# A change to a kernel

A Trainium2 kernel in Tile. Each change is traced through the code before it is run; then its result is given, and at the end why.

## The inputs

From the reference program:

~~~python
D_MODEL = 1024
BATCH = 1
SEQ = 512
DEPTH = 2
GRID_W = 64
EPS = 1e-6
S5_WIDTH = D_MODEL // 2
S5_GROUP = 16
S5_GROUPS = S5_WIDTH // S5_GROUP
S5_STATE = 64
S5_MAX_RE = -1e-4
HEAD_DIM = 64
N_Q_HEADS = (D_MODEL // 2) // HEAD_DIM
N_KV_HEADS = 2
Q_PER_KV = N_Q_HEADS // N_KV_HEADS
ATTN_WIDTH = N_Q_HEADS * HEAD_DIM
KV_WIDTH = N_KV_HEADS * HEAD_DIM
ROPE_AXIS_DIM = HEAD_DIM // 2
ROPE_FREQS = ROPE_AXIS_DIM // 2
ROPE_BASE = 10000.0
Q_BLOCK = 128
HYB_IN = S5_WIDTH + ATTN_WIDTH + 2 * KV_WIDTH
HYB_OUT = S5_WIDTH + ATTN_WIDTH
LRU_WIDTH = D_MODEL
LRU_HEADS = 16
LRU_BLOCK = LRU_WIDTH // LRU_HEADS
CONV_WIDTH = 4
CONV_LEFT = 2
LRU_C = 8.0
D_FF = 4 * D_MODEL
N_EVEN = (DEPTH + 1) // 2
N_ODD = DEPTH // 2
kernel_name = "hybrid_s5_gqa_rglru_encoder"
~~~

The reference program's inputs, by name, type and shape:

~~~text
x: float32 [1, 512, 1024]
c: float32 [1, 1024]
norm_w: float32 [2, 2, 1024]
ada_w: float32 [2, 1024, 6144]
ada_b: float32 [2, 6144]
mlp_w1: float32 [2, 1024, 4096]
mlp_w2: float32 [2, 4096, 1024]
final_norm_w: float32 [1024]
hyb_w_in: float32 [1, 1024, 1280]
s5_lam_re: float32 [1, 2, 32, 64]
s5_lam_im: float32 [1, 2, 32, 64]
s5_log_dt: float32 [1, 2, 32]
s5_b_re: float32 [1, 2, 32, 64, 16]
s5_b_im: float32 [1, 2, 32, 64, 16]
s5_c_re: float32 [1, 2, 32, 16, 64]
s5_c_im: float32 [1, 2, 32, 16, 64]
s5_d: float32 [1, 512]
s5_glu_w: float32 [1, 512, 512]
s5_glu_b: float32 [1, 512]
attn_q_norm: float32 [1, 64]
attn_k_norm: float32 [1, 64]
hyb_w_out: float32 [1, 1024, 1024]
rec_w_in: float32 [1, 1024, 2048]
rec_conv_w: float32 [1, 4, 1024]
rec_conv_b: float32 [1, 1024]
rec_ra_w: float32 [1, 2, 16, 64, 64]
rec_ra_b: float32 [1, 2, 1024]
rec_ix_w: float32 [1, 2, 16, 64, 64]
rec_ix_b: float32 [1, 2, 1024]
rec_lam: float32 [1, 2, 1024]
rec_w_out: float32 [1, 1024, 1024]
~~~

## The kernel

This version passes the check below. Parts that the changes do not touch are left out, as marked.

~~~python
import math
from contextlib import ExitStack
import numpy as np
import concourse.bacc as _bacc
import concourse.bass as bass
import concourse.tile as tile
from concourse import bass_utils, mybir
from concourse._compat import with_exitstack
F32 = mybir.dt.float32
F32R = mybir.dt.float32r
I32 = mybir.dt.int32
AF = mybir.ActivationFunctionType
ALU = mybir.AluOpType
AX = mybir.AxisListType
PSUM = bass.MemoryType.PSUM
P = 128
D = 1024
UNITS = 5
STEPS = ((2, 2),) * 5 + ((2, 1),) + ((0, 0),) * 2
SUMMED = (4, 5)
PREP_V = (2,)
EARLY, FIN = (0, 0, 2), (3, 4)
HK_HYB = ((12, 6), (16, 7))
HK_MLP = ((11, 6), (11, 6))
HK_RG = ((10, 5), (12, 6))
HK_OUT = ((7, 5), (1, 1))
MAGIC = 12582912.0
EPS = 1e-6
_COLS = {}
def _layout():
    off = 0
    for name, n in (
        ("c", 8), ("nw", 32), ("ab", 96), ("fnw", 8), ("glub", 4), ("cw", 32), ("cb", 8),
        ("rab", 16), ("ixb", 16), ("lam", 16), ("s5d", 16), ("lr", 32), ("li", 32), ("ldt", 32),
        ("qn", 64), ("kn", 64), ("qns", 64), ("kns", 64),
    ):
        _COLS[name] = (off, n)
        off += n
    return off
NCOL = _layout()
_CONST = {"ident": (0, 128), "cos": (128, 256), "sin": (384, 256), "dmask": (640, 64), "tmask": (704, 4), "kidx": (708, 64)}
NCONST = 772
LINE = 128
ROUNDED = ("hyb", "att", "s5", "out", "mlp")
XP = 640
class Kern:
    def __init__(self, ctx, tc):
        self.ctx = ctx
        self.tc = tc
        self.nc = tc.nc
        self.uid = 0
        self.pt = {}
        self.rounded = []
        self.hold = self.sel = None
        self.hooks = []
    def pool(self, ctx, name, bufs=1, **kw):
        pool = ctx.enter_context(self.tc.tile_pool(name=name, bufs=bufs, reuse_waits="tile", **kw))
        if name in ROUNDED:
            self.rounded.append(pool)
        return pool
    def nm(self, s):
        self.uid += 1
        return f"{s}_{self.uid}"
    def tl(self, pool, tag, shape, dt=F32, bufs=None):
        kw = {} if bufs is None else {"bufs": bufs}
        n = math.prod(shape[1:])
        full = -(-n // LINE) * LINE
        if full == n or not any(pool is q for q in self.rounded):
            return pool.tile(shape, dt, tag=tag, name=self.nm(tag), **kw)
        t = pool.tile([shape[0], full], dt, tag=tag, name=self.nm(tag), **kw)[:, 0:n]
        return t if len(shape) == 2 else t.rearrange("p (a b) -> p a b", b=shape[2])
    def weights(self, ctx, raw, split, cols=1024, **kw):
        self.hi_eng = self.lo_eng = None
        self.wp = self.pool(ctx, "wp", **kw)
        self.WR, self.WH, self.WC = raw, split, cols
    def banks(self, ctx, **tags):
        pool = self.pool(ctx, "pp", space=PSUM)
        for tag, n in tags.items():
            self.pt[tag] = (pool, n)
    def psum(self, tag="ps"):
        pool, n = self.pt[tag]
        return self.tl(pool, tag, [P, 512], bufs=n)
    def bank(self):
        tag = self.rot[self.ri % len(self.rot)]
        self.ri += 1
        return self.psum(tag)
    def rotate(self, tags):
        self.rot, self.ri = tags, 0
    def setup(self, cols, consts):
        nc, ctx = self.nc, self.ctx
        G, V = nc.gpsimd, nc.vector
# ... lines 92 to 95 left out
        self.hp = self.pool(ctx, "hp")
# ... lines 97 to 100 left out
        ct = self.cp.tile([P, NCOL], F32, tag="cols", name="cols_sb")
        nc.sync.dma_start(ct, cols)
        kt = self.cp.tile([P, NCONST], F32, tag="consts", name="consts_sb")
# ... lines 104 to 108 left out
        self.ones = self.cp.tile([P, 1], F32, tag="ones", name="ones")
        nc.vector.memset(self.ones, 1.0)
        self.quarter = self.cp.tile([P, 1], F32, tag="quarter", name="quarter")
        nc.vector.memset(self.quarter, math.pi / 2)
        self.sel = self.cp.tile([P, 32], F32, tag="sel", name="sel")
        self.glubh = self.cp.tile([P, 4], F32, tag="glubh", name="glubh")
        nc.vector.tensor_scalar(self.glubh, self.col["glub"], 0.5, None, op0=ALU.mult)
    def s5_params(self, sp, tp):
        nc = self.nc
        V = D = nc.vector
        W = 32
        lrin, li, ldt = self.col["lr"], self.col["li"], self.col["ldt"]
        def t(tag, w=W, dt=F32):
            return self.tl(tp, "sm_" + tag, [P, w], dt)
# ... lines 123 to 150 left out
        def reduce(a, n):
            D.tensor_scalar(n, a, 0.15915494309189535, MAGIC, op0=ALU.mult, op1=ALU.add)
            D.tensor_scalar(n, n, MAGIC, None, op0=ALU.subtract)
            for c in (c1, c2, c3):
                D.scalar_tensor_tensor(a, n, -c, a, op0=ALU.mult, op1=ALU.add)
            D.tensor_scalar(a, a, -pi, pi, op0=ALU.max, op1=ALU.min)
        def sincos(co, si, a, n):
            reduce(a, n)
            nc.vector.scalar_tensor_tensor(n, a, -1.0, a, op0=ALU.mult, op1=ALU.min)
            D.tensor_scalar(n, n, math.pi / 2, None, op0=ALU.add)
            nc.scalar.activation(si, a, AF.Sin)
            nc.scalar.activation(co, n, AF.Sin)
# ... lines 163 to 217 left out
            def b4(x):
                return x[:, sl].unsqueeze(2).to_broadcast([P, 16, 4])
# ... lines 220 to 247 left out
    def s5_units(self, sp):
        V = self.nc.gpsimd
        self.s5c, self.s5cd, self.s5u = [], [], {}
        for i in range(UNITS):
            pair = [sp.tile([P, 4, 2, 5, 16], F32, tag=f"s5c{i}{j}", name=f"s5c{i}{j}") for j in range(2)]
            for t in pair:
                V.memset(t.rearrange("p x g s c -> p (x g s c)"), 0.0)
            self.s5c.append(pair)
        self.s5dc = [sp.tile([P, 4, 64], F32, tag=f"s5dc{i}", name=f"s5dc{i}") for i in range(3)]
    def s5_direct(self, sp):
        for i in range(2):
            t = sp.tile([P, 4, 2, 64], F32, tag=f"s5cd{i}", name=f"s5cd{i}")
            self.nc.gpsimd.memset(t.rearrange("p x g n -> p (x g n)"), 0.0)
            self.s5cd.append(t)
    def s5_prep(self, tp, pg, d, bc_dram, eng):
        nc, s5 = self.nc, self.s5
        A = nc.scalar
# ... lines 265 to 269 left out
        def cprod(outr, outi, n, first, second, third, fourth):
            for out, (a1, b1), (a2, b2) in ((outr, first, second), (outi, third, fourth)):
                tmp = self.tl(tp, "s5ptmp", [P, 4, 5, 16], bufs=2)[:, :, 0:n]
                eng.tensor_tensor(out, a1[:, xs].unsqueeze(3).to_broadcast([P, 4, n, 16]),
                                  b1.unsqueeze(2).to_broadcast([P, 4, n, 16]), op=ALU.mult)
                eng.tensor_tensor(tmp, a2[:, xs].unsqueeze(3).to_broadcast([P, 4, n, 16]),
                                  b2.unsqueeze(2).to_broadcast([P, 4, n, 16]), op=ALU.mult)
                eng.tensor_tensor(out, out, tmp, op=ALU.add)
# ... lines 278 to 302 left out
    def s5_phase(self, sp, pg, d, eng):
        er = self.tl(sp, "s5er", [P, 4, 128], bufs=2)
        ei = self.tl(sp, "s5ei", [P, 4, 128], bufs=2)
        c, s = (t[:, d, pg % 2 * 4:pg % 2 * 4 + 4] for t in self.tabs)
        A = self.nc.scalar
        A.copy(er[:, :, 63:127], c)
        A.copy(ei[:, :, 63:127], s)
        A.copy(er[:, :, 0:63], c[:, :, 63:0:-1])
        A.mul(ei[:, :, 0:63], s[:, :, 63:0:-1], -1.0)
        ni = self.tl(sp, "s5ni", [P, 4, 128], bufs=2)
        A.mul(ni[:, :, 0:127], ei[:, :, 0:127], -1.0)
        return er, ei, ni
    def s5_lag(self, tp, pg, mats, d):
        nc = self.nc
        V = nc.vector
# ... lines 318 to 340 left out
    def s5_states(self, sp, pg, d, er, ei, ut):
        nc = self.nc
        V = nc.vector
# ... lines 344 to 372 left out
    def s5_turn(self, pg, d, er, ei, ni, vr, vi, eng, py):
# ... lines 374 to 381 left out
        V = self.nc.vector
# ... lines 383 to 410 left out
    def s5_ut(self, sp, sz):
        nc = self.nc
        ps = self.psum("p5")
        for x in range(4):
            nc.tensor.transpose(ps[:, x * 128:(x + 1) * 128], sz[:, x * 2:x * 2 + 2].rearrange("p g t c -> p (g t c)"), self.ident)
        ut = self.tl(sp, "s5ut", [P, 4, 128], bufs=2)
        nc.scalar.copy(ut.rearrange("p x j -> p (x j)"), ps)
        return ut
    def split(self, hi, lo, src, eng=None, lo_eng=None):
        nc = self.nc
        if eng is nc.gpsimd:
            nc.gpsimd.tensor_scalar(hi, src, 1.0, 0.0, op0=ALU.mult, op1=ALU.add)
        else:
            nc.scalar.copy(hi, src)
        (lo_eng or nc.vector).tensor_tensor(lo, src, hi.bitcast(F32), op=ALU.subtract)
    def wraw(self):
        return self.tl(self.wp, "wr", [P, self.WC], bufs=self.WR)
    def wtile(self, src, pool=None):
        nk, ncol = src.shape[0] // P, src.shape[1]
        n = nk * ncol
        raw = self.wraw()[:, 0:n]
        hi, lo = (self.tl(pool or self.wp, t, [P, self.WC], F32R, bufs=1 if pool else self.WH)[:, 0:n] for t in ("wh", "wl"))
        v = lambda t: t.rearrange("p (a n) -> p a n", a=nk)
        with self.tc.issue_after(self.hold.ins) if self.hold else ExitStack():
            self.wdma = self.nc.sync.dma_start(v(raw), src.rearrange("(a p) n -> p a n", p=P))
        self.split(hi, lo, raw, self.hi_eng, self.lo_eng)
        return v(hi), v(lo)
    def mm3(self, out, wh, wl, xh, xl, first, last):
        mm = self.nc.tensor.matmul
        mm(out, wh, xh, start=first, stop=False)
        mm(out, wh, xl, start=False, stop=False)
        mm(out, wl, xh, start=False, stop=last)
    def manual(self):
        return self.tc.manual_schedule(engines={mybir.EngineType.PE})
    def tick(self):
        if self.hooks:
            self.hooks[0][0] -= 1
            if self.hooks[0][0] <= 0:
                self.hooks.pop(0)[1]()
    def flush(self):
        while self.hooks:
            self.hooks.pop(0)[1]()
    def chunk(self, outs, hi, lo, act, c, kk, tok, first, last, lead=lambda o: True, a0=0):
        mm = self.nc.tensor.matmul
        for o, out in enumerate(outs):
            sl = slice(o * P, (o + 1) * P)
            for a in range(a0, a0 + kk):
                xh, xl = (t[:, tok] for t in act[c * kk + a])
                wh, wl = hi[:, a, sl], lo[:, a, sl]
                mm(out, wh, xh, start=first and a == a0 and lead(o), stop=False, skip_group_check=True)
                mm(out, wh, xl, start=False, stop=False, skip_group_check=True)
                mm(out, wl, xh, start=False, stop=last and a == a0 + kk - 1, skip_group_check=True)
                self.tick()
    def lin_steps(self, ps, w, act, col0, order=None):
        nt = len(ps)
        kk = 8 // nt
        chunks = list(range(len(act) // kk)) if order is None else order
        for i, c in enumerate(chunks):
            hi, lo = self.wtile(w[c * kk * P:(c + 1) * kk * P, col0:col0 + nt * P])
            self.chunk(ps, hi, lo, act, c, kk, slice(0, 512), i == 0, i == len(chunks) - 1)
            yield
    def lin(self, w, act, col0, nt=4, order=None):
        ps = [self.bank() for _ in range(nt)]
        for _ in self.lin_steps(ps, w, act, col0, order):
            pass
        return ps
    def lin_half(self, w, act, col0, nt, order=None, fresh=False):
# ... lines 478 to 480 left out
        for hf in range(2):
# ... lines 482 to 485 left out
            for i, c in enumerate(chunks):
                if hf == 0:
                    ws.append(self.wtile(w[c * kk * P:(c + 1) * kk * P, col0:col0 + nt * P]))
                self.chunk(outs, *ws[i], act, c, kk, slice(hf * 256, hf * 256 + 256), i == 0, i == len(chunks) - 1,
                           lambda o: o % 2 == 0)
            yield outs
    def mm3_tok(self, out, xh, xl, wh, wl, first, last):
        mm = self.nc.tensor.matmul
        mm(out, xh, wh, start=first, stop=False, skip_group_check=True)
        mm(out, xh, wl, start=False, stop=False, skip_group_check=True)
        mm(out, xl, wh, start=False, stop=last, skip_group_check=True)
    def s5_in(self, win, u, half, sz):
        ps = [self.psum(("p5", "ps")[half]) for _ in range(2)]
# ... lines 499 to 510 left out
    def cact(self):
        nc = self.nc
        c = self.col["c"]
        th = self.tl(self.cp, "cth", [P, 8])
        nc.scalar.activation(th, c, AF.Tanh, scale=0.5)
        ca = self.cp.tile([P, 8], F32, tag="cact", name="cact")
        nc.vector.scalar_tensor_tensor(ca, th, 1.0, c, op0=ALU.add, op1=ALU.mult)
        nc.vector.tensor_scalar(ca, ca, 0.5, None, op0=ALU.mult)
        self.ca = ca
        self.mod = {}
    def ada(self, pool, aw, l, q, tag):
        nc = self.nc
        acc = self.tl(pool, "acc", [P, 1024], bufs=1)
        for k in range(8):
            raw = self.wraw()
            nc.sync.dma_start(raw, aw[l, k * 128:(k + 1) * 128, q * 1024:(q + 1) * 1024])
            if k == 0:
                nc.vector.tensor_scalar(acc, raw, self.ca[:, 0:1], None, op0=ALU.mult)
            else:
                nc.vector.scalar_tensor_tensor(acc, raw, self.ca[:, k:k + 1], acc, op0=ALU.mult, op1=ALU.add)
        part = self.tl(pool, "accs", [P, 32], bufs=2)
        for i in range(2):
# ... lines 533 to 535 left out
        ps = self.psum(tag)
        for i in range(4):
            nc.tensor.matmul(ps[i * 32:i * 32 + 32, 0:8], self.sel, part[:, i::4], start=True, stop=True)
        m = self.cp.tile([P, 8], F32, tag=f"mod{l}{q}", name=f"mod{l}{q}")
        o = l * 48 + q * 8
        nc.vector.tensor_tensor(m, ps[:, 0:8], self.col["ab"][:, o:o + 8], op=ALU.add)
        if q in (1, 4):
            o = l * 16 + (q // 3) * 8
            nc.vector.scalar_tensor_tensor(m, m, 1.0, self.col["nw"][:, o:o + 8], op0=ALU.add, op1=ALU.mult)
        self.mod[(l, q)] = m
    def ada_half(self, aw, l, q, half, tag, eng=None, acc=None, raws=None, trn=None):
        nc = self.nc
        acc = self.tl(self.sp, "nacc", [P, 512]) if acc is None else acc()
        c0 = q * 1024 + half * 512
        for k in range(8):
            raw = raws()
            self.adma = nc.scalar.dma_start(raw, aw[l, k * 128:(k + 1) * 128, c0:c0 + 512])
            if k == 0:
                (eng or nc.vector).tensor_scalar(acc, raw, self.ca[:, 0:1], None, op0=ALU.mult)
            elif eng:
                eng.tensor_scalar(raw, raw, self.ca[:, k:k + 1], None, op0=ALU.mult)
                eng.tensor_tensor(acc, acc, raw, op=ALU.add)
            else:
                nc.vector.scalar_tensor_tensor(acc, raw, self.ca[:, k:k + 1], acc, op0=ALU.mult, op1=ALU.add)
        def finish():
            ps = self.psum(tag)
            if trn:
                tr = raws()
                nc.vector.transpose(tr, acc)
                part = trn()
                nc.vector.reduce_sum(part, tr.rearrange("p (a i) -> p a i", i=32), axis=AX.X)
                for i in range(4):
                    nc.tensor.matmul(ps[i * 32:i * 32 + 32, 0:4], self.sel, part[:, i::4], start=True, stop=True)
            else:
                for k in range(4):
                    nc.tensor.matmul(ps[:, k:k + 1], acc[:, k * 128:(k + 1) * 128], self.ones, start=True, stop=True)
            if half == 0:
                self.mod[(l, q)] = self.cp.tile([P, 8], F32, tag=f"mod{l}{q}", name=f"mod{l}{q}")
            m = self.mod[(l, q)][:, half * 4:half * 4 + 4]
            o = l * 48 + q * 8 + half * 4
            nc.vector.tensor_tensor(m, ps[:, 0:4], self.col["ab"][:, o:o + 4], op=ALU.add)
            if q in (1, 4):
                o = l * 16 + (q // 3) * 8 + half * 4
                nc.vector.scalar_tensor_tensor(m, m, 1.0, self.col["nw"][:, o:o + 4], op0=ALU.add, op1=ALU.mult)
        return finish
    def ada_load(self, aw, cb):
        raws = []
        for k in range(8):
            raw = self.tl(self.ap, "actb" if k % 2 else "acta", [P, 2, 256], bufs=8)
            c0 = cb * 256
            self.nc.sync.dma_start(raw, aw[0, k * P:(k + 1) * P, 0:2048].rearrange("p (q n) -> p q n", q=2)[:, :, c0:c0 + 256])
            raws.append(raw)
        return raws
    def ada_block(self, pool, raws, cb, ps, direct=()):
        nc = self.nc
        acc = self.tl(pool, "pexp", [P, 512], bufs=3)
        flat = [raw.rearrange("p q n -> p (q n)") for raw in raws]
        for k in range(8):
            if k in direct:
                for i in range(4):
                    nc.tensor.matmul(ps[:, i:i + 1], flat[k][:, i * P:(i + 1) * P], self.ca[:, k:k + 1],
                                     start=k == direct[0] and i == 0, stop=False, skip_group_check=True)
            elif k == 0:
                nc.vector.tensor_scalar(acc, flat[k], self.ca[:, 0:1], None, op0=ALU.mult)
            else:
                nc.vector.scalar_tensor_tensor(acc, flat[k], self.ca[:, k:k + 1], acc, op0=ALU.mult, op1=ALU.add)
        for i in range(4):
            nc.tensor.matmul(ps[:, i:i + 1], acc[:, i * P:(i + 1) * P], self.ones, start=not direct and i == 0, stop=True, skip_group_check=True)
        m = self.tl(self.cp, f"modb{cb}", [P, 4])
        ab = self.col["ab"].rearrange("p (q n) -> p q n", n=8)[:, 0:2, cb * 2:cb * 2 + 2]
        nc.vector.tensor_tensor(m.rearrange("p (q n) -> p q n", q=2), ps[:, 0:4].rearrange("p (q n) -> p q n", q=2), ab, op=ALU.add)
        nc.vector.scalar_tensor_tensor(m[:, 2:4], m[:, 2:4], 1.0, self.col["nw"][:, cb * 2:cb * 2 + 2], op0=ALU.add, op1=ALU.mult)
        return m
    def rsqrt(self, pool, src, n, div, tag):
        nc = self.nc
        V = nc.vector
        x = self.tl(pool, tag + "x", [P, n])
        y = self.tl(pool, tag + "y", [P, n])
        a = self.tl(pool, tag + "a", [P, n])
        V.tensor_scalar(x, src, 1.0 / div, EPS, op0=ALU.mult, op1=ALU.add)
        nc.scalar.activation(y, x, AF.Sqrt)
        V.reciprocal(y, y)
        V.tensor_tensor(a, y, y, op=ALU.mult)
        V.scalar_tensor_tensor(a, a, -0.5, x, op0=ALU.mult, op1=ALU.mult)
        V.scalar_tensor_tensor(y, a, 1.5, y, op0=ALU.add, op1=ALU.mult)
        return y
    def rstd_bc(self, h, tag):
        nc = self.nc
        acc = self.tl(self.sp, "nacc", [P, 512])
        for k in range(8):
            if k == 0:
                nc.scalar.activation(acc, h[k], AF.Square)
                continue
            sq = self.tl(self.sp, "nt", [P, 512], bufs=2)
# ... lines 630 to 639 left out
    def norm_tile(self, h, bc, s, sh):
        nc = self.nc
        t = self.tl(self.sp, "nt", [P, 512], bufs=2)
        nc.vector.scalar_tensor_tensor(t, h, s, bc, op0=ALU.mult, op1=ALU.mult)
        hi = self.tl(self.ap, "acta", [P, 512], F32R, bufs=8)
        lo = self.tl(self.ap, "actb", [P, 512], F32R, bufs=8)
        nc.scalar.activation(hi, t, AF.Identity, bias=sh)
        self.last = nc.vector.scalar_tensor_tensor(lo, t, sh, hi.bitcast(F32), op0=ALU.add, op1=ALU.subtract)
        return hi, lo
    def square_add(self, h, k, halves):
        nc = self.nc
        if k == 0:
            self.acc = self.tl(self.sp, "nacc", [P, 512])
        for hf in halves:
            sl = slice(hf * 256, hf * 256 + 256)
            if k == 0:
                nc.scalar.activation(self.acc[:, sl], h[:, sl], AF.Square)
                continue
            sq = self.tl(self.sp, "sq", [P, 256], bufs=2)
            nc.scalar.activation(sq, h[:, sl], AF.Square)
            nc.vector.tensor_tensor(self.acc[:, sl], self.acc[:, sl], sq, op=ALU.add)
    def square_part(self, h, hf):
        sq = self.tl(self.sp, "sq", [P, 256], bufs=2)
        self.nc.scalar.activation(sq, h[:, hf * 256:hf * 256 + 256], AF.Square)
        return sq
    def rstd_half(self, bc, hf, sqs):
        nc = self.nc
        o = bc[:, hf * 256:hf * 256 + 256]
        src = [self.acc[:, hf * 256:hf * 256 + 256]] + sqs
        for t in range(2):
            for i, x in enumerate(src):
                nc.tensor.matmul(o[:, t:t + 1], x[:, t * P:t * P + P], self.ones, start=i == 0, stop=i == len(src) - 1)
        return self.rsqrt(self.sp, o[:, 0:2], 2, float(D), f"nr{hf}")
    def rstd_spread(self, bc, hf, y):
        o = bc[:, hf * 256:hf * 256 + 256]
        for t in range(2):
            self.nc.tensor.matmul(o[:, t * P:(t + 1) * P], y[:, t:t + 1].to_broadcast([P, P]), self.ident, start=True, stop=True)
        return o
    def boundary(self, groups, w, act, h, upd, s=None, sh=None, out=None, order=None, side=(), pools=None, tags=("acta", "actb"),
                 wts=None, pre=(), pn=("pn", "pn"), hk=((11, 6), (11, 6))):
        nc = self.nc
# ... lines 681 to 694 left out
        def finish(hf, rs):
            sl = slice(hf * 256, hf * 256 + 256)
            ov = out.rearrange("(a p) n -> p a n", p=P)
            pr = [self.tl(self.ap, "acta", [P, 2, 256], bufs=8) for _ in range(4)]
            for j in range(4):
                for a in range(2):
                    k = 2 * j + a
                    nc.vector.scalar_tensor_tensor(pr[j][:, a], h[k][:, sl], self.col["fnw"][:, k:k + 1], rs, op0=ALU.mult, op1=ALU.mult)
                nc.sync.dma_start(ov[:, 2 * j:2 * j + 2, sl], pr[j])
        def norm(hf, rs):
            sl = slice(hf * 256, hf * 256 + 256)
            for k in range(8):
                if hf == 0:
                    u[k] = tuple(self.tl(q, tag, [P, 512], F32R, bufs=8) for q, tag in zip(pools or (self.ap, self.ap), tags))
                hi, lo = (z[:, sl] for z in u[k])
                if k % 2 == 0:
                    tt = self.tl(self.sp, "nt", [P, 512], bufs=2)
                t = tt[:, k % 2 * 256:k % 2 * 256 + 256]
                nc.vector.scalar_tensor_tensor(t, h[k][:, sl], s[:, k:k + 1], rs, op0=ALU.mult, op1=ALU.mult)
                nc.scalar.activation(hi, t, AF.Identity, bias=sh[:, k:k + 1])
                nc.vector.scalar_tensor_tensor(lo, t, sh[:, k:k + 1], hi.bitcast(F32), op0=ALU.add, op1=ALU.subtract)
        def stats(hf, sqs):
            bc = self.psum(pn[hf])
            y = self.rstd_half(bc, hf, sqs)
            def spread():
                (norm if out is None else finish)(hf, self.rstd_spread(bc, hf, y))
            self.hooks.insert(0, [hk[hf][1], spread])
        with self.manual():
            for hf, outs in enumerate(self.lin_half(w, act, c0 * P, nt, order)):
                self.flush()
                sqs = []
                for o in range(nt):
# ... lines 727 to 729 left out
                    else:
                        sqs.append(self.square_part(h[c0 + o], hf))
                self.hooks.append([hk[hf][0], lambda hf=hf, sqs=sqs: stats(hf, sqs)])
            if out is not None:
                self.flush()
        return u
    def rope_tables(self, hp):
        nc = self.nc
        self.rope = {}
        for nmx, w, ws in (("q", "qn", "qns"), ("k", "kn", "kns")):
            wc = hp.tile([P, 4, 64], F32, tag=f"rc{nmx}", name=f"rc{nmx}")
            wsn = hp.tile([P, 4, 64], F32, tag=f"rs{nmx}", name=f"rs{nmx}")
            for o, tab, wt in ((wc, "cos", w), (wsn, "sin", ws)):
                nc.gpsimd.tensor_tensor(o, self.col[tab].rearrange("p (t d) -> p t d", t=4),
                                        self.col[wt].unsqueeze(1).to_broadcast([P, 4, 64]), op=ALU.mult)
            self.rope[nmx] = (wc, wsn)
    def rope_apply(self, hp, ps, nh, t, which, out, eng):
        V = self.nc.vector
        wc, ws = self.rope[which]
        src = ps.rearrange("p (h a d) -> p h a d", h=nh, a=2)
        m = self.tl(hp, "tmp", [P, 512], bufs=3)[:, 0:nh * 64].rearrange("p (h a d) -> p h a d", h=nh, a=2)
        o = out.rearrange("p h (a d) -> p h a d", a=2)
        bt = lambda z: z[:, t].rearrange("p (a d) -> p a d", a=2).unsqueeze(1).to_broadcast([P, nh, 2, 32])
        V.tensor_tensor(o, src, bt(wc), op=ALU.mult)
        V.tensor_tensor(m, src[:, :, ::-1], bt(ws), op=ALU.mult)
        eng.tensor_tensor(o, o, m, op=ALU.add)
    def head_ss(self, hp, ps, nh, dst):
        sq = self.tl(hp, "tmp", [P, 512], bufs=3)[:, 0:nh * 64]
        self.nc.scalar.activation(sq, ps, AF.Square)
        self.nc.vector.reduce_sum(dst, sq.rearrange("p (h d) -> p h d", h=nh), axis=AX.X)
    def attn_kv(self, hp, psk):
        nc = self.nc
        V = nc.vector
# ... lines 763 to 767 left out
        self.vp = hp.tile([P, 4, 2, 64], F32, tag="vp", name="vp")
# ... lines 769 to 775 left out
        for v in range(2):
# ... lines 777 to 781 left out
            hi = hp.tile([P, 512], F32R, tag=f"kth{v}", name=f"kth{v}")
            lo = hp.tile([P, 512], F32R, tag=f"ktl{v}", name=f"ktl{v}")
            nc.scalar.copy(hi, ps)
            V.tensor_tensor(lo, ps, hi.bitcast(F32), op=ALU.subtract)
            self.kt.append((hi, lo))
    def attn_q(self, hp, psq):
        nc = self.nc
        ss = self.tl(hp, "qss", [P, 4, 8])
        self.qr = []
        for t in range(4):
            self.head_ss(hp, psq[t], 8, ss[:, t])
            o = hp.tile([P, 8, 2, 64], F32, tag=f"qr{t}", name=f"qr{t}")
            self.rope_apply(hp, psq[t], 8, t, "q", o[:, :, 0], nc.gpsimd)
            self.qr.append(o)
            nc.scalar.copy(o[:, :, 1].bitcast(F32R), o[:, :, 0])
            nc.gpsimd.tensor_tensor(o[:, :, 0], o[:, :, 0], o[:, :, 1], op=ALU.subtract)
        self.rq = self.rsqrt(hp, ss.rearrange("p t h -> p (t h)"), 32, 64.0, "rq")
        nc.vector.tensor_scalar(self.rq, self.rq, 0.125, None, op0=ALU.mult)
        self.esum = self.tl(hp, "esum", [P, 8, 4])
    def attn_q2(self, qp, h):
        nc = self.nc
        ps = self.psum("pt")
        for t in range(4):
            nc.tensor.transpose(ps[:, t * 128:(t + 1) * 128], self.qr[t][:, h].rearrange("p u d -> p (u d)"), self.ident)
        q2 = self.tl(qp, "q2", [P, 512], F32R, bufs=2)
        nc.scalar.copy(q2, ps)
        return q2
    def attn_s(self, qp, h, t, q2):
        nc = self.nc
        T = nc.tensor
        kh, kl = self.kt[h // 4]
        sl = slice(t * 128, (t + 1) * 128)
        s = self.psum(f"pa{t % 2}")
        T.matmul(s, q2[:, sl], kh, start=True, stop=False)
        T.matmul(s, q2[:, sl], kl, start=False, stop=True)
        nb = self.tl(qp, "nb", [P, 1], bufs=4)
        nc.vector.reduce_max(nb, s, axis=AX.X, negate=True)
        p = self.tl(qp, "pexp", [P, 512], bufs=3)
        r = self.rq[:, t * 8 + h:t * 8 + h + 1]
        nc.scalar.activation(nb, nb, AF.Identity, scale=r)
        self.exp = nc.scalar.activation(p, s, AF.Exp, bias=nb, scale=r, accum_out=self.esum[:, h, t:t + 1])
        return p
    def attn_t(self, p):
        nc = self.nc
        pt = self.psum("pt")
        for kb in range(4):
            nc.tensor.transpose(pt[:, kb * 128:(kb + 1) * 128], p[:, kb * 128:(kb + 1) * 128], self.ident)
        pts = self.tl(self.qp, "pts", [P, 512], bufs=2)
        nc.scalar.copy(pts, pt)
        return pts
    def attn_v(self, h, t, pts, po):
        h2, v = h % 2, h // 4
        for kb in range(4):
            self.nc.tensor.matmul(po[h2 * 64:h2 * 64 + 64, t * 128:(t + 1) * 128], self.vp[:, kb, v], pts[:, kb * 128:(kb + 1) * 128],
                                  start=(kb == 0), stop=(kb == 3))
    def attention(self, hp, qp, yatt):
        AH = 2
        self.qp = qp
        steps = [(h, t) for h in range(8) for t in range(4)]
        q2 = {0: self.attn_q2(qp, 0)}
        ps = {}
        po = pend = None
        for i in range(32 + AH + 1):
            if i < 32:
                h, t = steps[i]
                if t == 1 and h < 7:
                    q2[h + 1] = self.attn_q2(qp, h + 1)
                ps[i] = self.attn_s(qp, h, t, q2[h])
            self.drain = i >= 32
            yield "S"
            if pend is not None:
                yatt.append(self.attn_finish(hp, pend, po))
                pend = None
                yield "F"
            j = i - AH
            if 0 <= j < 32:
                h, t = steps[j]
                if h % 2 == 0 and t == 0:
                    po = self.psum("po")
                pts = self.attn_t(ps.pop(j))
                yield "T"
                self.attn_v(h, t, pts, po)
                if h % 2 == 1 and t == 3:
                    pend = h // 2
            yield "E"
    def step(self, att):
        for m in att:
            if m == "E":
                return
    def attn_finish(self, hp, pr, po):
# ... lines 872 to 881 left out
        nc.vector.tensor_tensor(y, po, y, op=ALU.mult)
        hi = self.tl(self.ap, "acta", [P, 512], F32R, bufs=8)
        lo = self.tl(self.ap, "acta", [P, 512], F32R, bufs=8)
        self.split(hi, lo, y)
        return hi, lo
    def gelu2(self, g):
        nc = self.nc
        t = self.tl(self.sp, "nt", [P, 512], bufs=2)
        nc.scalar.activation(t, g, AF.Square)
        nc.vector.scalar_tensor_tensor(t, t, 1.0 / 0.044715, g, op0=ALU.add, op1=ALU.mult)
        nc.scalar.activation(t, t, AF.Tanh, scale=0.044715 * math.sqrt(2.0 / math.pi))
        nc.vector.scalar_tensor_tensor(g, t, 1.0, g, op0=ALU.add, op1=ALU.mult)
    def fill(self, op, gts, yatt, acts, gluw, wout, outs):
        nc = self.nc
        def piece(ps, w, a, act, first=False, last=False):
            for o, out in enumerate(ps):
                self.chunk([out], w[0][:, :, o * P:(o + 1) * P], w[1][:, :, o * P:(o + 1) * P], [act], -a, 1, slice(0, 512), first, last, a0=a)
        ins = []
        for g in gts:
            hi = self.tl(self.ap, "actb", [P, 512], F32R, bufs=8)
            lo = self.tl(self.ap, "actb", [P, 512], F32R, bufs=8)
            self.split(hi, lo, g, nc.gpsimd)
            ins.append((hi, lo))
        pa = [self.psum("p5") for _ in range(2)]
        wa = self.wtile(wout[512:1024, 0:256], op)
# ... lines 907 to 910 left out
        for i in range(2):
            ps = [self.psum("pb0"), self.psum("py")]
            for a in range(4):
                piece(ps, gw[i], a, ins[a], a == 0, a == 3)
                yield
            for o in range(2):
                g = gts[2 * i + o]
                th = self.tl(op, "gth", [P, 512], bufs=2)
                nc.scalar.activation(th, ps[o], AF.Tanh, bias=self.glubh[:, 2 * i + o:2 * i + o + 1], scale=0.25)
                nc.vector.scalar_tensor_tensor(g, th, 1.0, g, op0=ALU.add, op1=ALU.mult)
                hi = self.tl(op, "ys5", [P, 512], F32R, bufs=8)
                lo = self.tl(op, "ys5", [P, 512], F32R, bufs=8)
                nc.scalar.mul(hi, g, 0.25)
                nc.vector.scalar_tensor_tensor(lo, g, 0.25, hi.bitcast(F32), op0=ALU.mult, op1=ALU.subtract)
                acts.append((hi, lo))
        ws = [self.wtile(wout[0:512, i * 256:i * 256 + 256]) for i in range(2)]
        pb = [self.psum("pb0"), self.psum("py")]
        for a in (0, 2):
            for i, ps in enumerate((pa, pb)):
                for j in range(2):
                    piece(ps, ws[i], a + j, acts[a + j], i == 1 and a + j == 0)
                    yield
        wb = self.wtile(wout[512:1024, 256:512])
        piece(pa, wa, 2, yatt[2])
        yield
        for a in range(3):
            piece(pb, wb, a, yatt[a])
            yield
        for ps, w in ((pa, wa), (pb, wb)):
            piece(ps, w, 3, yatt[3], last=True)
            yield
        outs += [pa, pb]
    def hybrid(self, rctx, bctx, xT, aw, win, bc, gluw, wout):
        nc = self.nc
        mm = nc.tensor.matmul
        ctx, pctx, wctx, pbctx, sctx = (ExitStack() for _ in range(5))
        hp = self.pool(ctx, "hyb")
        tp = self.pool(pctx, "prep", side="right")
        qp = self.pool(ctx, "att")
        sp = self.pool(sctx, "s5")
        self.bp = sp
        self.s5_units(sp)
        self.weights(wctx, 3, 3, 768)
        self.banks(bctx, p5=2)
        self.banks(pbctx, ps=6)
        prep = lambda i: self.s5_lag(tp, i // 2, self.s5_prep(tp, i // 2, i % 2, bc, self.PREP[i]), i % 2)
        x = []
        for k in range(8):
            t = self.tl(self.hp, "h", [P, 512], bufs=9)
            nc.sync.dma_start(t, xT[k * P:(k + 1) * P])
            x.append(t)
        raws = self.ada_load(aw, 0)
        params = self.s5_params(sp, tp)
        next(params)
        u, w, mods = [], [], []
        psm = self.psum("p5")
        xbc = self.rstd_bc(x, ("ps", "p5"))
        psq = [self.psum() for _ in range(4)]
        psk = [self.psum() for _ in range(2)]
        for k in range(8):
            cb, a = k // 2, k % 2
            if a == 0:
                mods.append(self.ada_block(qp, raws, cb, psm[:, cb * 4:cb * 4 + 4], (1, 3, 5, 7) if cb == 0 else ()))
                w += [self.wtile(win[i * P:(i + 1) * P, 512:1280]) for i in (k, k + 1)]
                if cb < 3:
                    raws = self.ada_load(aw, cb + 1)
            m = mods[cb]
            wh, wl = w[k]
            xh, xl = self.norm_tile(x[k], xbc, m[:, 2 + a:3 + a], m[:, a:a + 1])
            u.append((xh, xl))
            for t in range(4):
                sl = slice(t * P, (t + 1) * P)
                self.mm3_tok(psk[t // 2][:, (t % 2) * 256:(t % 2) * 256 + 256], xh[:, sl], xl[:, sl], wh[:, 0, 512:768], wl[:, 0, 512:768],
                             k == 0 and t % 2 == 0, k == 7 and t % 2 == 1)
            for t in range(4):
                sl = slice(t * P, (t + 1) * P)
                self.mm3_tok(psq[t], xh[:, sl], xl[:, sl], wh[:, 0, 0:512], wl[:, 0, 0:512], k == 0, k == 7)
        with self.tc.issue_after(self.last.ins):
            next(params)
            self.rope_tables(self.pool(wctx, "rope"))
            self.s5_tables(sp, 0)
        accs = [self.tl(self.hp, "h", [P, 512], bufs=9) for _ in range(sum(EARLY))]
        sz = [self.tl(self.hp, "h", [P, 8, 4, 16], bufs=9) for _ in range(4)]
        self.s5_in(win, u, 0, sz)
        prep(0)
        prep(1)
        self.attn_kv(hp, psk)
        self.attn_q(hp, psq)
        self.mods0 = mods0 = [(2, 0), (2, 1), (4, 0), (4, 1), (3, 0), (3, 1)]
        nt = lambda: self.tl(self.sp, "nt", [P, 512], bufs=2)
        fins = []
        for half in range(3):
            if half == 2:
                self.s5_in(win, u, 1, sz)
            for _ in range(EARLY[half]):
                fins.append(self.ada_half(aw, 0, *mods0.pop(0), "p5", acc=lambda: accs[len(fins)], raws=nt))
        wctx.close()
        pbctx.close()
        wctx = ExitStack()
        lp = self.pool(wctx, "loop")
        self.lp = lp
        self.s5_direct(lp)
        for tag, n in self.PB:
            self.banks(bctx, **{tag: n})
        yatt, gts, uts, pys = [], [], [], []
        att = self.attention(hp, qp, yatt)
        out = lambda pg: self.s5_out(lp, pg, uts[pg], pys[pg], gts[pg])
        for i in range(8):
            pg, d = i // 2, i % 2
            if i == 0:
                uts.append(self.s5_ut(lp, sz[0]))
            if d == 1 and pg < 3:
                uts.append(self.s5_ut(lp, sz[pg + 1]))
            if d == 0:
                gts.append(self.tl(self.hp, "h", [P, 512], bufs=9))
            e = self.s5_phase(lp, pg, d, self.POST[i][0])
            if i == 3:
                self.s5_tables(sp, 1)
            v = self.s5_states(lp, pg, d, *e[:2], uts[pg])
            if d == 0:
                pys.append(self.psum("py"))
            self.s5_turn(pg, d, *e, *v, self.POST[i][1], pys[pg])
            for _ in range(STEPS[i][0]):
# ... lines 1034 to 1053 left out
        for k in range(8):
            nc.sync.dma_start(self.xs[k], xT[k * P:(k + 1) * P])
        behind = lambda: self.tc.issue_after(self.scan.ins)
        with behind():
            for g in gts:
                self.gelu2(g)
        acts, ps = [], []
        fill = self.fill(op, gts, yatt, acts, gluw, wout, ps)
        with self.tc.manual_schedule(engines={mybir.EngineType.PE}):
            for m in att:
                with behind():
                    for _ in range((m in "FT") + (m == "T" and self.drain)):
                        next(fill)
# ... lines 1067 to 1069 left out
        return op, acts + yatt, ps
    def hybrid_out(self, ap2, op, acts, ps, wout, aw):
        nc = self.nc
        h = []
        for q, half in self.mods0:
            self.ada_half(aw, 0, q, half, "po", None, lambda: self.tl(op, "aacc", [P, 512], bufs=2),
                          lambda: self.tl(op, "araw", [P, 512], bufs=4), lambda: self.tl(op, "accs", [P, 16], bufs=1))()
        def upd(k, sl, ps):
            if k == len(h):
                h.append(self.tl(self.hp, "h", [P, 512], bufs=9))
            nc.vector.scalar_tensor_tensor(h[k][:, sl], ps, self.mod[(0, 2)][:, k:k + 1], self.xs[k][:, sl], op0=ALU.mult, op1=ALU.add)
        u = self.boundary(((0, 2), (2, 2), (4, 4)), wout, acts, h, upd, lambda: self.mod[(0, 4)], lambda: self.mod[(0, 3)],
                          order=(2, 0, 1, 3), pools=(ap2, self.ap), tags=("actc", "actb"), wts=self.mw, pre=ps, pn=("pt", "pn"), hk=HK_HYB)
        return h, u
    def mlp(self, u, h, w1, w2, g2, side=(), **end):
        nc = self.nc
        side = list(side)
        with ExitStack() as ctx:
            mp = self.pool(ctx, "mlp")
            hid = []
            def hidden(o, sl, ps):
                if o == len(hid):
                    hid.append((self.tl(mp, "hid", [P, 512], F32R, bufs=32), self.tl(mp, "hid", [P, 512], F32R, bufs=32)))
                hi, lo = (t[:, sl] for t in hid[o])
                r = self.tl(mp, "mr", [P, 512], bufs=2)[:, sl]
                nc.scalar.activation(r, ps, AF.Relu)
                sq = self.tl(mp, "msq", [P, 512], bufs=2)[:, sl]
                nc.vector.tensor_tensor(sq, r, r, op=ALU.mult)
                self.last_a = nc.scalar.activation(hi, r, AF.Square)
                self.last_v = nc.vector.tensor_tensor(lo, sq, hi.bitcast(F32), op=ALU.subtract)
            def upd(k, sl, ps):
                nc.vector.scalar_tensor_tensor(h[k][:, sl], ps, g2()[:, k:k + 1], h[k][:, sl], op0=ALU.mult, op1=ALU.add)
            full = slice(0, 512)
            for c in range(2):
                del hid[:]
                for g in range(4):
                    if c == 0 and g == 0:
                        self.hold = self.wdma
                        with self.manual():
                            for hf, outs in enumerate(self.lin_half(w1, u, 0, 4, fresh=True)):
                                for o in range(4):
# ... lines 1111 to 1128 left out
    def rglru(self, u, h, win, gw, wout, g1, s, sh):
        nc = self.nc
        V, A, G = nc.vector, nc.scalar, nc.gpsimd
        self.hi_eng = G
        self.rotate(["ps"])
        with ExitStack() as ctx:
            rp = self.pool(ctx, "rg")
            sp4, nsp4, hra, hix = self.rg
            gws = []
            def gate_weights(n):
                for k in range(len(gws), min(n, 8)):
                    raw = self.tl(rp, "gw", [P, 512], bufs=2)
                    nc.sync.dma_start(raw, gw[:, k * 512:(k + 1) * 512])
                    gws.append(raw)
            gate_weights(2)
            perm = lambda t, n=512: t.rearrange("p (j t) -> p t j", t=4)
            tok = lambda t: t.rearrange("p (t j) -> p t j", j=P)
            hfs = [None] * 8
            def fetch(k, ps, hf, xp):
                if xp is None:
                    xp = self.tl(rp, "xp", [P, XP], bufs=4)
                    G.memset(xp[:, 0:2], 0.0)
                    G.memset(xp[:, 514:515], 0.0)
                ts = slice(0, 4) if hf is None else slice(2 * hf, 2 * hf + 2)
                A.copy(perm(xp[:, 2:514])[:, ts], tok(ps))
                return xp
            def conv(k, xp):
                xc = self.tl(rp, "xc", [P, 512], bufs=3) if k % 4 < 3 else self.tl(self.hp, "h", [P, 512], bufs=9)
                cw = self.col["cw"]
                G.tensor_scalar(xc, xp[:, 0:512], cw[:, 4 * k:4 * k + 1], self.col["cb"][:, k:k + 1], op0=ALU.mult, op1=ALU.add)
                for w in range(1, 4):
                    V.scalar_tensor_tensor(xc, xp[:, w:w + 512], cw[:, 4 * k + w:4 * k + w + 1], xc, op0=ALU.mult, op1=ALU.add)
                return xc
            def split2(hi, lo, src, scalar=None):
                if scalar:
                    A.copy(hi, src)
                else:
                    G.tensor_scalar(hi, src, 1.0, 0.0, op0=ALU.mult, op1=ALU.add)
                V.tensor_tensor(lo, src, hi.bitcast(F32), op=ALU.subtract)
            def gate_split(k):
                hi = self.tl(rp, "gwh", [P, 512], F32R, bufs=2)
                lo = self.tl(rp, "gwl", [P, 512], F32R, bufs=2)
                split2(hi, lo, gws[k])
                return hi, lo
            def parts(k, xc):
                xh, xl = (self.tl(rp, t, [P, 512], F32R, bufs=2) for t in ("xh", "xl"))
                split2(xh, xl, xc, k >= 4)
                return xc, xh, xl
            both = lambda t: t.rearrange("p (d n) -> p d n", d=2)
            def gates(k, xc, xh, xl):
# ... lines 1179 to 1197 left out
                return (a, th, ti), (sig, last)
            def behind(ins):
                st = ExitStack()
                for i in ins:
                    st.enter_context(self.tc.issue_after(i.ins))
                return st
# ... lines 1204 to 1216 left out
            def branch(ps, after, gg=()):
                gg = list(gg)
                with behind(after):
                    for o in range(4):
                        if o == len(gg):
                            gg.append(self.tl(rp, "xp", [P, XP], bufs=4)[:, 0:512])
                        last = (A.activation(gg[o], ps[o], AF.Gelu_apprx_tanh),)
                return gg, last
            def merge(g, gg):
                for o in range(4):
                    if o % 2 == 0:
                        hi2, lo2 = (both(self.tl(rp, t, [P, 1024], F32R, bufs=4)) for t in ("a", "ti"))
                    hi, lo = hi2[:, o % 2], lo2[:, o % 2]
                    V.tensor_tensor(tok(gg[o]), tok(gg[o]), perm(hfs[g * 4 + o]), op=ALU.mult)
                    A.copy(hi, gg[o])
                    V.tensor_tensor(lo, gg[o], hi.bitcast(F32), op=ALU.subtract)
                    ys.append((hi, lo))
# ... lines 1234 to 1274 left out
            def upd(k, sl, ps):
                V.scalar_tensor_tensor(h[k][:, sl], ps, g1[:, k:k + 1], h[k][:, sl], op0=ALU.mult, op1=ALU.add)
            return self.boundary(((0, 4), (4, 4)), wout, ys, h, upd, s, sh, hk=HK_RG)
    def rg_coef(self, pool):
        V, A = self.nc.vector, self.nc.scalar
        with self.tc.issue_after(self.last_a.ins), self.tc.issue_after(self.last_v.ins):
            self.rg_decay(pool, V, A)
# ... lines 1282 to 1296 left out
    def log1p(self, pool, e, ab):
        nc = self.nc
        V, A = nc.vector, nc.scalar
# ... lines 1300 to 1310 left out
def tile_kernel(ctx, tc, cols, consts, xT, bc, gw, ada_w, win0, gluw, wout0, w1, w2, win1, wout1, out):
    K = Kern(ctx, tc)
# ... lines 1313 to 1323 left out
    K.mw, (K.wp, K.WR, K.WH) = (K.wp, K.WR, K.WH), hw
# ... lines 1325 to 1351 left out
def _s5_state(a):
    return a.reshape(2, 16, 2, 64).transpose(2, 3, 0, 1).reshape(128, 32)
def _s5_ldt(a):
    return np.broadcast_to(a.reshape(2, 16, 2, 1), (2, 16, 2, 64)).transpose(2, 3, 0, 1).reshape(128, 32)
def _s5_d(d):
    v = np.broadcast_to(d.reshape(4, 2, 2, 2, 1, 16), (4, 2, 2, 2, 4, 16))
    return v.transpose(2, 4, 5, 0, 1, 3).reshape(128, 16)
def _s5_bc(b_re, b_im, c_re, c_im):
    def st(a):
        return a.reshape(2, 4, 4, 2, 64, 16).transpose(0, 1, 3, 4, 2, 5).reshape(2, 4, 128, 4, 16)
    parts = [st(b_re), st(b_im), st(c_re.transpose(0, 1, 3, 2)), st(c_im.transpose(0, 1, 3, 2))]
    return np.ascontiguousarray(np.stack(parts, axis=3).reshape(8, 128, 256))
def _cols_feat(a):
    a = np.asarray(a).reshape(-1, a.shape[-1] // 128, 128)
    return a.transpose(2, 0, 1).reshape(128, -1)
_HALF = np.arange(64).reshape(2, 2, 16).transpose(1, 0, 2).reshape(64)
def _pack_cols(v):
    out = np.zeros((128, NCOL), np.float32)
    for k, a in v.items():
        o, n = _COLS[k]
        out[:, o:o + n] = a
    return out
def _gate_blocks(ra, ix):
    w = np.stack([ra, ix], axis=1).reshape(2, 2, 8, 2, 64, 64)
    out = np.zeros((2, 64, 2, 2, 8, 2, 64), np.float32)
    for i in range(2):
        out[i, :, :, :, :, i] = w[:, :, :, i].transpose(3, 0, 1, 2, 4)
    return out.reshape(128, 4, 8, 128).transpose(0, 2, 1, 3).reshape(128, 4096)
def _prepare(x, c, norm_w, ada_w, ada_b, mlp_w1, mlp_w2, final_norm_w, hyb_w_in, s5_lam_re, s5_lam_im, s5_log_dt,
             s5_b_re, s5_b_im, s5_c_re, s5_c_im, s5_d, s5_glu_w, s5_glu_b, attn_q_norm, attn_k_norm, hyb_w_out,
             rec_w_in, rec_conv_w, rec_conv_b, rec_ra_w, rec_ra_b, rec_ix_w, rec_ix_b, rec_lam, rec_w_out):
    A = np.asarray
# ... lines 1384 to 1403 left out
def _output(out):
    return np.ascontiguousarray(out.reshape(1024, 4, 128).transpose(2, 1, 0)).reshape(1, 512, 1024)
_INS = [("cols", [128, NCOL]), ("consts", [128, NCONST]), ("xT", [1024, 512]), ("bc", [8, 128, 256]), ("gw", [128, 4096]),
        ("ada_w", [2, 1024, 6144]), ("win0", [1024, 1280]), ("gluw", [512, 512]), ("wout0", [1024, 1024]),
        ("w1", [2, 1024, 4096]), ("w2", [2, 4096, 1024]), ("win1", [1024, 2048]), ("wout1", [1024, 1024])]
def kernel(**inputs):
    arrays = _prepare(**inputs)
    nc = _bacc.Bacc("TRN2", target_bir_lowering=False, num_devices=1, dynamic_dma_scratch_size=2048)
    aps = [nc.dram_tensor(n, s, F32, kind="ExternalInput").ap() for n, s in _INS]
    aps.append(nc.dram_tensor("out", [1024, 512], F32, kind="ExternalOutput").ap())
    with tile.TileContext(nc, schedule_with_timeline_sim=True) as tc:
        tile_kernel(tc, *aps)
    if not nc.is_finalized():
        nc.finalize()
    res = bass_utils.run_bass_kernel_spmd(nc, [{n: a for (n, _), a in zip(_INS, arrays)}], core_ids=[0])
    out = np.asarray(res.results[0]["out"])
    return _output(out)
~~~

## The check

Each version is built for the chip and then run in the instruction-level simulator with its race detector on. The run must end, and the outputs must be finite and agree with the reference within bounds. A version can fail by a data race, a semaphore race, a deadlock, NaN or inf, wrong values, a read of memory that it has not written, or a refusal by the build. The simulator fills memory that was never written with NaN and refuses most reads of bytes that still belong to an earlier tile. Tile gives a tile its slot at its first write; tiles of one tag take their slots in the order in which the code first writes them, while other ready work may be reordered; a deadlock over slots is found when the kernel is built.

## Change 1, to the kernel above

~~~diff
--- before.py
+++ after.py
@@ -578,10 +578,19 @@
                 o = l * 16 + (q // 3) * 8 + half * 4
                 nc.vector.scalar_tensor_tensor(m, m, 1.0, self.col["nw"][:, o:o + 4], op0=ALU.add, op1=ALU.mult)
         return finish
-    def ada_load(self, aw, cb):
+    def ada_load(self, aw, cb, hp, qp):
         raws = []
         for k in range(8):
-            raw = self.tl(self.ap, "actb" if k % 2 else "acta", [P, 2, 256], bufs=8)
+            if cb < 2:
+                raw = self.tl(self.ap, "actb" if k % 2 else "acta", [P, 2, 256], bufs=8)
+            elif cb == 2:
+                if k % 2 == 0:
+                    pair = hp.tile([P, 4, 256], F32, tag=f"qr{k // 2}", name=f"raw{k // 2}")
+                raw = pair[:, k % 2 * 2:k % 2 * 2 + 2]
+            elif k < 4:
+                raw = hp.tile([P, 2, 256], F32, tag=("kth0", "ktl0", "kth1", "ktl1")[k], name=f"rawk{k}")
+            else:
+                raw = self.tl(qp, ("pts", "q2")[k % 2], [P, 2, 256], bufs=2)
             c0 = cb * 256
             self.nc.sync.dma_start(raw, aw[0, k * P:(k + 1) * P, 0:2048].rearrange("p (q n) -> p q n", q=2)[:, :, c0:c0 + 256])
             raws.append(raw)
@@ -959,7 +968,7 @@
             t = self.tl(self.hp, "h", [P, 512], bufs=9)
             nc.sync.dma_start(t, xT[k * P:(k + 1) * P])
             x.append(t)
-        raws = self.ada_load(aw, 0)
+        raws = self.ada_load(aw, 0, hp, qp)
         params = self.s5_params(sp, tp)
         next(params)
         u, w, mods = [], [], []
@@ -970,10 +979,11 @@
         for k in range(8):
             cb, a = k // 2, k % 2
             if a == 0:
-                mods.append(self.ada_block(qp, raws, cb, psm[:, cb * 4:cb * 4 + 4], (1, 3, 5, 7) if cb == 0 else ()))
+                with self.tc.issue_after(self.last.ins) if k else ExitStack():
+                    mods.append(self.ada_block(qp, raws, cb, psm[:, cb * 4:cb * 4 + 4], (1, 3, 5, 7) if cb == 0 else ()))
                 w += [self.wtile(win[i * P:(i + 1) * P, 512:1280]) for i in (k, k + 1)]
                 if cb < 3:
-                    raws = self.ada_load(aw, cb + 1)
+                    raws = self.ada_load(aw, cb + 1, hp, qp)
             m = mods[cb]
             wh, wl = w[k]
             xh, xl = self.norm_tile(x[k], xbc, m[:, 2 + a:3 + a], m[:, a:a + 1])
~~~

### Trace

1. The diff, in order.
- `ada_load` gains `hp, qp`. For `cb < 2` it keeps tags `acta`/`actb`.
- For `cb == 2` it makes four `[P, 4, 256]` tiles under `qr0`..`qr3` in `hp` and hands out halves.
- For `cb == 3`, k = 0..3 take `kth0`, `ktl0`, `kth1`, `ktl1` in `hp`; k = 4..7 take `pts`, `q2`, `pts`, `q2` in `qp`, bufs 2.
- Both call sites in `hybrid` pass `hp, qp`.
- The `ada_block` call is wrapped in `issue_after(self.last.ins)` when k is not 0.

2. Are the names bound? `hp = self.pool(ctx, "hyb")` and `qp = self.pool(ctx, "att")` stand well above the first call. `pair` is assigned at k = 0, 2, 4, 6 and read at k and k+1, so k = 1 reads the pair made at k = 0. `self.last` is set by `norm_tile`; at k = 0 the conditional picks `ExitStack()` before `self.last.ins` is evaluated. At k = 2, 4, 6 it is the Vector subtraction of tiles 1, 3, 5. The printed code has only these two callers. Binding is sound.

3. Shapes and bytes. `attn_q` makes `qr{t}` as `[P, 8, 2, 64]`, 1024 fp32 or 4096 bytes per partition; the new pair is 4 x 256 = 1024, also 4096. `kth{v}`/`ktl{v}` are `[P, 512]`, 2048 bytes; `[P, 2, 256]` is 2048. `pts` and `q2` are `[P, 512]` with bufs 2, and the new requests name bufs 2 as well. No tag grows and no tag is new, so no pool total rises. In `tl`, `qp` is a rounded pool, but n = 512 is a multiple of `LINE`, so the plain tile is returned.

4. Does the half of a pair serve as an operand? `pair[:, 0:2]` and `pair[:, 2:4]` are contiguous 512-element runs per partition. `raw.rearrange("p q n -> p (q n)")` therefore merges step 256 x 2 with step 1 x 256 into one dim. The DMA source slice is `[128, 2, 256]`, matching. The partition dim is dim 0 throughout. Partition starts and element alignment are unchanged in kind. Legal.

5. Is every byte written before it is read? Trip cb = 2: eight DMAs, two for each pair, cover rows 0:2 and 2:4. `ada_block` reads `flat[0]`..`flat[7]`, each the very view its own DMA filled. Trip cb = 3: k = 4 and k = 6 are two separate `pts` tiles in two slots, k = 5 and k = 7 two `q2` tiles. All four live at once, and two slots per tag hold them. Nothing unwritten is read.

6. Could the later owners of these slots overwrite a live raw tile, or read stale data? `attn_kv` first writes `kth0` by `nc.scalar.copy(hi, ps)`, and `attn_q` first writes `qr{t}` in `rope_apply` with `V.tensor_tensor(o, src, ...)`. Both come after the loop in code, so under each tag the raw tile is first. The tile framework makes the new tile's first write wait for the release, which depends on every accessor: the DMA and the Vector read. `qr` has bufs 1, so this wait is real, and it is on work that finishes before `psk`/`psq` are complete anyway, because block 2 feeds `norm_tile` 4 and 5, which feed matmuls into those banks. `q2` and `pts` are written later still in `attention`. That closes the ordering.

7. Precision type: raw tiles are F32, while `kth`, `ktl` and `q2` are F32R under the same tags. Does an F32R matmul see raw bits? Its operands are the later tiles `hi`, `lo`, `q2`, which are wholly written by `nc.scalar.copy` and `V.tensor_tensor`. The raw tiles of blocks 2 and 3 are read only by Vector, as `direct` is empty for them. Closed by `(1, 3, 5, 7) if cb == 0 else ()`.

8. The `acta`/`actb` ring, 8 slots each. Raw tiles of block 0 take 4, of block 1 take 4, then `u` 0..7 take 8, in that code order. `u` 0..3 take slots freed by `ada_block` 0; `u` 4..7 take those freed by `ada_block` 1. Before the change, blocks 2 and 3 also went through the ring; now the demand is 16 tiles in 8 slots. Does the new edge form a cycle here? Block 1's Vector work waits for `norm_tile` 1, which needs only the second freed slot of block 0. Block 2 waits for `norm_tile` 3, needing four slots of block 0. Block 3 waits for `norm_tile` 5, needing slots of block 1. Block 0 has no edge. Each wait points to earlier code. No cycle.

9. The other resources on that chain. `norm_tile` 1 needs `m` of block 0, the broadcast `xbc` and `nt`, bufs 2. The `pexp` tag has 3 slots, and block cb's `acc` is freed by its four matmuls. For weights, three `wh`/`wl` slots: tiles 0, 1, 2 fit, tile 3 waits for the k = 0 matmuls, which need `norm_tile` 0. `wtile` is outside the `with`, so its Vector subtractions get no edge. In the code the loads of block 2 come after the weight DMAs of tiles 2 and 3; `wr` slot reuse there waits only for the splits of tiles 0 and up. Block 2's DMAs need empty `qr` slots that no earlier tile holds. Nothing waits forward.

10. What does the edge do to data? `issue_after` adds an ordering from instructions on Vector to an earlier Vector instruction; data dependencies still carry their own semaphores. The TensorE instructions in the block get none and depend on `acc`. In PSUM, `psm` columns cb x 4 to cb x 4 + 4 keep the same flags: `start=not direct and i == 0` clears bits of the bank, which per the Trainium skill's PSUM page leaves data alone, and each block's columns are overwritten by its own matmuls. The Vector reads of `psm` are the same tensor, serialized by bank. Arithmetic order is unchanged, so values are equal.

11. DMA hazards: the two halves of a pair go to disjoint bytes, so their unordered completion, which the Trainium skill's DMA page warns of, harms nothing; the reader waits for each. Lines of `hybrid` and `attn_kv` are left out; the printed first writes are enough here.

12. Weighing: no fault was found. The riskiest access is the raw pair in `qr{t}`, one slot shared with the rotated queries; it is closed by the release wait at `rope_apply`'s first write, with equal 4096-byte sizes. A small risk remains in slot scheduling with the new edge. The forecast is that the version passes.

Verdict before the run: it passes the check (chance of passing: 86 in 100).

### Result

The version passed the check.

## Why change 1 passed

A near version deadlocked:

~~~text
DeadlockException: Deadlock detected!
Tile s5par_290_1458 (needed by I-1459, InstDMACopy from kernel.py::268) is waiting for a slot of tag 's5par' of pool 'prep' (bufs=2); all of that tag's slots are held by s5par_176_910, s5par_191_962.
Tile s5dd_304_1504 (needed by I-1505, InstTensorTensor from kernel.py::330) is waiting for a slot of tag 's5dd' of pool 'prep' (bufs=1); all of that tag's slots are held by s5dd_190_956.
Tile wh_128_613 (needed by I-616, InstTensorCopy from kernel.py::424) is waiting for a slot of tag 'wh' of pool 'wp' (bufs=3); all of that tag's slots are held by wh_103_503, wh_106_509, wh_125_607.
[cut]
~~~

From that version to this one:

~~~diff
--- before.py
+++ after.py
@@ -579,8 +579,17 @@
                 nc.vector.scalar_tensor_tensor(m, m, 1.0, self.col["nw"][:, o:o + 4], op0=ALU.add, op1=ALU.mult)
         return finish
-    def ada_load(self, aw, cb):
+    def ada_load(self, aw, cb, hp, qp):
         raws = []
         for k in range(8):
-            raw = self.tl(self.ap, "actb" if k % 2 else "acta", [P, 2, 256], bufs=8)
+            if cb < 2:
+                raw = self.tl(self.ap, "actb" if k % 2 else "acta", [P, 2, 256], bufs=8)
+            elif cb == 2:
+                if k % 2 == 0:
+                    pair = hp.tile([P, 4, 256], F32, tag=f"qr{k // 2}", name=f"raw{k // 2}")
+                raw = pair[:, k % 2 * 2:k % 2 * 2 + 2]
+            elif k < 4:
+                raw = hp.tile([P, 2, 256], F32, tag=("kth0", "ktl0", "kth1", "ktl1")[k], name=f"rawk{k}")
+            else:
+                raw = self.tl(qp, ("pts", "q2")[k % 2], [P, 2, 256], bufs=2)
             c0 = cb * 256
             self.nc.sync.dma_start(raw, aw[0, k * P:(k + 1) * P, 0:2048].rearrange("p (q n) -> p q n", q=2)[:, :, c0:c0 + 256])
@@ -960,5 +969,5 @@
             nc.sync.dma_start(t, xT[k * P:(k + 1) * P])
             x.append(t)
-        raws = self.ada_load(aw, 0)
+        raws = self.ada_load(aw, 0, hp, qp)
         params = self.s5_params(sp, tp)
         next(params)
@@ -975,5 +984,5 @@
                 w += [self.wtile(win[i * P:(i + 1) * P, 512:1280]) for i in (k, k + 1)]
                 if cb < 3:
-                    raws = self.ada_load(aw, cb + 1)
+                    raws = self.ada_load(aw, cb + 1, hp, qp)
             m = mods[cb]
             wh, wl = w[k]
~~~

The place that could most easily break is the `acta`/`actb` ring, 8 slots per tag, once `ada_block` must follow `self.last`. The near version has that edge but sends all four raw blocks through the ring.

At k = 4 there, `u` 0..3 hold 4 slots of each tag and block 3's raw tiles, loaded before `norm_tile` 4, hold the other 4. The `u` tiles stay live for `s5_in`. So `norm_tile` 4 waits for a raw tile of block 3 to be released. Only `ada_block` for block 3 releases one, and `issue_after(self.last.ins)` puts its Vector work behind `norm_tile` 5. That is a cycle, from the code.

The message, cut, lists `wh`, `s5par` and `s5dd` waiters, likely stuck behind it; it names no `acta` tile.

In this version `if cb < 2:` keeps only blocks 0 and 1 in the ring: 4 + 4 raw slots, then 8 `u` tiles. `u` 4 and 5 reuse block 1's slots, freed by work that waits only for `norm_tile` 1. Blocks 2 and 3 sit in `qr`, `kth`/`ktl`, `pts` and `q2`, first reused after the loop.

The kernel before the change used the ring for all blocks but had no edge, so block 3's work could run before `norm_tile` 4.

On a chip. No chip run of this version is shown, and a pass in the simulator leaves that open.

The trace in hindsight. The forecast was right. Step 8 decided it: 4 + 4 raw tiles and 8 `u` tiles per tag, each edge reaching back to a `norm_tile` whose slots are freed by earlier blocks. Step 8 did not count the ring with all four blocks in it, where the edge closes a cycle. Step 12 names the `qr{t}` pair as the riskiest access, while the near version's run, by the count, points at the ring. Step 6 rested partly on `attn_kv`, of which lines are left out. The pass settles the doubt about slot scheduling with the new edge in step 12, and the slot sharing in steps 5 and 6 in the simulator only.

To carry over. When an ordering edge is added to the work that frees a ring's slots, count, trip by trip, whether the instruction it waits for needs a slot of that ring that only the delayed work frees.
